# A change to a kernel

A Trainium2 kernel in raw Bass. Each change is traced through the code before it is run; then its result is given, and at the end why.

## The inputs

From the reference program:

~~~python
D_MODEL = 1024
BATCH = 1
SEQ = 512
DEPTH = 2
CHUNK = 64
Q_BLOCK = 128
PLE_DIM = 256
EPS = 1e-6
NEG_INF = -1e30
SGU_WIDTH = 512
SGU_GROUPS = 4
SGU_GROUP_DIM = SGU_WIDTH // SGU_GROUPS
SGU_BLOCK = 128
POOL_WINDOWS = (2, 4, 8, 16)
POOL_WIDTH = 512
POOL_GROUPS = len(POOL_WINDOWS)
POOL_GROUP_DIM = POOL_WIDTH // POOL_GROUPS
MLA_HEADS = 4
MLA_NOPE = 128
MLA_ROPE = 64
MLA_QK = MLA_NOPE + MLA_ROPE
MLA_V = 128
MLA_WIDTH = MLA_HEADS * MLA_V
MLA_Q_RANK = 256
MLA_KV_RANK = 128
ROPE_THETA = 10000.0
SB_HEADS = 4
SB_HEAD_DIM = 128
SB_WIDTH = SB_HEADS * SB_HEAD_DIM
N_BRANCH = 4
IN_SIZES = (SGU_WIDTH, SGU_WIDTH, SGU_WIDTH,
            POOL_WIDTH, POOL_WIDTH,
            MLA_Q_RANK, MLA_KV_RANK, MLA_ROPE, MLA_WIDTH,
            SB_WIDTH, SB_WIDTH, SB_WIDTH, SB_WIDTH,
            N_BRANCH * D_MODEL)
N_IN = sum(IN_SIZES)
kernel_name = 'hybrid_gated_parallel_streaming_block'
~~~

The reference program's inputs, by name, type and shape:

~~~text
x: float32 [1, 512, 1024]
p: float32 [2, 1, 512, 256]
positions: int32 [1, 512]
norm_g: float32 [2, 1024]
w_in: float32 [2, 1024, 9664]
ln_v_g: float32 [2, 512]
ln_v_b: float32 [2, 512]
sgu_w: float32 [2, 4, 128, 128]
sgu_b: float32 [2, 4, 128]
w_a_out: float32 [2, 512, 1024]
pool_w: float32 [2, 4, 128, 128]
pool_scale: float32 [2, 512]
w_b_out: float32 [2, 512, 1024]
cq_norm_g: float32 [2, 256]
w_uq: float32 [2, 256, 768]
ckv_norm_g: float32 [2, 128]
w_ukv: float32 [2, 128, 1024]
q_norm_g: float32 [2, 192]
k_norm_g: float32 [2, 192]
w_c_out: float32 [2, 512, 1024]
w_d_out: float32 [2, 512, 1024]
w_o: float32 [2, 1024, 1024]
w_ple: float32 [2, 256, 1024]
ple_norm_g: float32 [2, 1024]
w_ple_gate: float32 [2, 1024, 1024]
~~~

## The kernel

This version passes the check below. Parts that the changes do not touch are left out, as marked.

~~~python
from contextlib import ExitStack
import numpy as np
import concourse.bass as bass
from concourse import mybir
F32 = mybir.dt.float32
F32R = mybir.dt.float32r
BF16 = mybir.dt.bfloat16
I32 = mybir.dt.int32
ALU = mybir.AluOpType
ACT = mybir.ActivationFunctionType
AXIS_X = mybir.AxisListType.X
P = 128
D_MODEL, SEQ, DEPTH = 1024, 512, 2
# ... lines 14 to 17 left out
ROPE = 64
HALF = ROPE // 2
QK = P + ROPE
EPS = 1e-6
NEG = -1e30
# ... lines 23 to 26 left out
LAT = 448
# ... lines 28 to 40 left out
        names += [f"kq{p}", f"gb{d}", f"yb{2 * p}", f"gb{d + 1}", f"gb{d + 2}", f"yb{2 * p + 1}", f"gb{d + 3}",
                  f"cz{2 * p}", f"cz{2 * p + 1}"]
    names += [f"dv{i}" for i in range(4)] + ["dq0", "dk0", "au0"]
    for n in range(G):
        if n < G - 1:
            names += [f"az{n}", f"dq{n + 1}", f"dk{n + 1}", f"dz{n}", f"au{n + 1}"]
        else:
            names += [f"az{n}", "gc0", "gc1", f"dz{n}"]
    for i in range(KD // 2):
        d, e = 2 * i, 2 * i + 1
        names += ([f"gc{d}", f"gc{e}"] if i else []) + [f"yc{i}", f"ga{d}", f"gd{d}", f"yad{d}", f"ga{e}", f"gd{e}", f"yad{e}"]
    names += [f"wo{d}" for d in range(KD)] + ["ple0", "ple1"] + [f"gate{d}" for d in range(KD)]
    return names
ORDER = chunk_order()
ROWS_BY = "av2"
AT = {name: j for j, name in enumerate(ORDER)}
CHUNKS = len(ORDER)
def columns(*parts):
    made, at = {}, 0
    for name, width in parts:
        made[name] = slice(at, at + width)
        at += width
    return made, at
PC, PARAMS = columns(("norm", KD), ("ple", KD), ("pool", G), ("cq", 2), ("ckv", 1), ("qn", 1), ("qr", 1),
                     ("kn", 1), ("kr", 1))
CC, CONSTS = columns(("ident", P), ("ones", P), ("negtri", P), ("neg_i", P), ("mask_c", P), ("mask_d", P),
                     ("keep", 1), ("inv_edge", G * PAD), ("inv_win", G), ("freq", 1))
SM, SMALL = columns(("v", TB), ("eps_v", TB), ("root", TB), ("r", TB), ("lat_sum", 2 * TB), ("lat_root", 2 * TB),
                    ("lat_inv", 2 * TB), ("bn", 6 * TB), ("mv", 2 * TB), ("ln_root", TB), ("ln_inv", TB),
                    ("kr_sum", TB), ("qk_sum", 16), ("qk_root", 16), ("qk_inv", 16), ("rq", 8), ("neg_rq", 8),
                    ("top", 8), ("bias", 8), ("total", 8), ("inv_total", 8), ("pool_gain", G), ("ln_col", 2 * G))
ROW_AT = {3: 0, 2: 512, 0: 896, 1: 1024}
COL_AT = {0: 0, 1: 512, 3: 896, 2: 1024}
# ... lines 74 to 79 stand in the diff
PI_IN = 3.1415925
ROUND = 12582912.0
def after(n):
    assert n >= 0
    return n + 1
class Steps:
    def __init__(self, done):
        self.done, self.n = done, 0
    def next(self):
        self.n += 1
        return self.n
def build(nc, x_in, p_in, pos_in, w_in, par_in, rows_in, const_in, out):
    ctx = ExitStack()
    with ctx:
        def sb(name, shape, dt=F32):
            return ctx.enter_context(nc.sbuf_tensor(name, shape, dt))
        K = 1024
        CH = 8 * P * 4
        ARENA = 85 * K
        WIDE = G * SEQ
        x = sb("x", [P, KD * SEQ])
        h_hi = sb("h_hi", [P, KD * SEQ], F32R)
        h_lo = sb("h_lo", [P, KD * SEQ], F32R)
        act_at = (nc.sbuf_base + 31) // 32 * 32
        sb("act", [P, 4 * WIDE])
        w_hi_t = [sb(f"w_hi{s}", [P, 8, P], F32R) for s in range(RING)]
        ident = sb("ident", [P, P])
        ones = sb("ones", [P, P])
        ones_r = sb("ones_r", [P, P], F32R)
        mask_d = sb("mask_d", [P, P])
        keep = sb("keep", [P, 1])
        edge = sb("edge", [P, G * PAD])
        cs_tok = sb("cs_tok", [P, TB, 2, HALF])
        gain_row = sb("gain_row", [P, 2, 2, HALF])
        q_cos = sb("q_cos", [P, TB, 2, HALF])
        q_sin = sb("q_sin", [P, TB, 2, HALF])
# ... lines 116 to 146 left out
        lat_t, krs, r_b, n_t, xh = plan(
            58, 79, ("lat_t", [TB, 3 * P], F32), ("krs", [TB, 2, HALF], F32), ("r_b", [SEQ], F32),
# ... lines 149 to 154 left out
        (krr,) = plan(83, 84, ("krr", [TB, 2, HALF], F32))
        pos_i, pos_f, freq = plan(22, 23, ("pos_i", [TB], I32), ("pos_f", [TB], F32), ("freq", [G + 1], F32))
        ang, turns, freq_b = plan(22.5, 24, ("ang", [TB, HALF], F32), ("turns", [TB, HALF], F32), ("freq_b", [P], F32))
        (freq_row,) = plan(21.5, 22, ("freq_row", [HALF], F32))
# ... lines 159 to 165 left out
        k_tok, q_tok, k_rot, q_rot = plan(
            60, 72, ("k_tok", [TB, PAIR, P], F32), ("q_tok", [TB, PAIR, P], F32),
            ("k_rot", [TB, PAIR, 2, HALF], F32), ("q_rot", [TB, PAIR, 2, HALF], F32))
        prob, pt_hi, pt_lo, sz_c, th_b, tmp = plan(
            60, 83, ("prob", [TRI], F32), ("pt_hi", [TRI], F32R), ("pt_lo", [TRI], F32R), ("sz_c", [SEQ], F32),
            ("th_b", [2, SEQ], F32), ("tmp", [SEQ], F32))
        (q_swap,) = plan(81, 83, ("q_swap", [TB, PAIR, 2, HALF], F32))
        (k_swap,) = plan(13, 14, ("k_swap", [TB, 2, HALF], F32))
        d_hi, d_lo = plan(24, 40, ("d_hi", [WIDE], F32R), ("d_lo", [WIDE], F32R))
        dq_hi, dq_lo, dk_hi, dk_lo, z_s, sp, s_hi, s_lo, sz_a, sz_d = plan(
            40, 72, *[(n, [SEQ], F32R) for n in ("dq_hi", "dq_lo", "dk_hi", "dk_lo")],
            ("z_s", [TRI], F32), ("sp", [TRI], F32), ("s_hi", [TRI], F32R), ("s_lo", [TRI], F32R),
            *[(n, [SEQ], F32) for n in ("sz_a", "sz_d")])
        (past,) = plan(72, 77, ("past", [TRI], F32))
        m_hi, m_lo = plan(40, 72, ("m_hi", [KD, SEQ], F32R), ("m_lo", [KD, SEQ], F32R))
        (m_part,) = plan(72, 76, ("m_part", [2, SEQ], F32))
        (th,) = plan(77, 85, ("th", [4, SEQ], F32))
        (e,) = plan(0, 16, ("e", [KD, SEQ], F32))
        p_raw, p_hi = plan(16, 24, ("p_raw", [2, SEQ], F32), ("p_hi", [2, SEQ], F32R))
        (p_lo,) = plan(32, 36, ("p_lo", [2, SEQ], F32R))
        o_acc, o_sq, o_r, o_t = plan(72, 84, ("o_acc", [SEQ], F32), ("o_sq", [2, SEQ], F32), ("o_r", [SEQ], F32),
                                     ("o_t", [2, SEQ], F32))
        o_hi, o_lo = plan(80, 84, ("o_hi", [SEQ], F32R), ("o_lo", [SEQ], F32R))
        ps = ctx.enter_context(nc.psum_tensor("ps", [P, 8 * 512], F32))
        def bank(b, n=512):
            return ps[:, b * 512:b * 512 + n]
        def banks(b, n, width):
            return ps[:, b * 512:(b + n) * 512].rearrange("p (b c) -> p b c", b=n)[:, :, 0:width]
        def sem(name):
            return ctx.enter_context(nc.semaphore(name))
        def sems(names):
            return [sem(n) for n in names.split()]
        x_loaded = [sem(f"x_loaded{d}") for d in range(KD)]
        pos_loaded, par_loaded, const_loaded, rows_loaded, p_loaded, out_stored = sems(
            "pos_loaded par_loaded const_loaded rows_loaded p_loaded out_stored")
        first_hi_made, first_lo_made, last_half = sems("first_hi_made first_lo_made last_half")
        raw_loaded = [sem(f"raw_loaded{s}") for s in range(RING)]
        slot_done = [sem(f"slot_done{s}") for s in range(RING)]
        w_hi_made, w_lo_made, mix_lo_made, mix_hi_kept = sems("w_hi_made w_lo_made mix_lo_made mix_hi_kept")
        dve_step, act_step = sems("dve_step act_step")
        ones_made, consts_made, rope_args, rope_sines, freq_made, freq_ready = sems(
            "ones_made consts_made rope_args rope_sines freq_made freq_ready")
        hx_hi_made, hx_made, n_squared, n_summed, n_total, n_var, n_root, n_diag, rb_ready, rb_made = sems(
            "hx_hi_made hx_made n_squared n_summed n_total n_var n_root n_diag rb_ready rb_made")
        gain_diag, gain_ready, gain_taken, h_scaled, h_hi_made, h_made = sems(
            "gain_diag gain_ready gain_taken h_scaled h_hi_made h_made")
        lat_squared, lat_var, lat_root, lat_scaled, lat_taken, lat_ready, lat_hi_made, lat_made = sems(
            "lat_squared lat_var lat_root lat_scaled lat_taken lat_ready lat_hi_made lat_made")
        ln_var, ln_root, ln_taken, vn_hi_made, ln_made, wsum_ready, off_made = sems(
            "ln_var ln_root ln_taken vn_hi_made ln_made wsum_ready off_made")
        bx_copied, trail_made, v_ready, v_hi_made, v_made = sems("bx_copied trail_made v_ready v_hi_made v_made")
        pool_hi_made, pool_made, p_ready, pooled, bz_tanh, b_made, b_hi_made, act_b_made = sems(
            "pool_hi_made pool_made p_ready pooled bz_tanh b_made b_hi_made act_b_made")
        mix_ready, mix_taken, krr_made = sems("mix_ready mix_taken krr_made")
        k_ready, k_squared, q_squared, q_taken, qk_var, qk_root, k_made, q_rotated = sems(
            "k_ready k_squared q_squared q_taken qk_var qk_root k_made q_rotated")
        t_ready, t_hi_made, t_made = sems("t_ready t_hi_made t_made")
        s_ready, s_max, exp_made, p_made, pt_ready, pt_hi_made, pt_made, oc_ready, oc_gated, oc_hi_made, act_c_made = sems(
            "s_ready s_max exp_made p_made pt_ready pt_hi_made pt_made oc_ready oc_gated oc_hi_made act_c_made")
        gb_tanh, yb_ready, yb_taken, cz_tanh, cz_taken = sems("gb_tanh yb_ready yb_taken cz_tanh cz_taken")
        dv_hi_made, dv_made, dq_made, dk_hi_made, dk_made = sems("dv_hi_made dv_made dq_made dk_hi_made dk_made")
        z_ready, z_masked, z_log, past_made, a_exp, at_ready, a_made, a_split, od_ready, od_gated, od_hi_made, act_d_made = sems(
            "z_ready z_masked z_log past_made a_exp at_ready a_made a_split od_ready od_gated od_hi_made act_d_made")
        az_tanh, az_taken, a_gated, a_hi_made, act_a_made, dz_tanh, dz_taken = sems(
            "az_tanh az_taken a_gated a_hi_made act_a_made dz_tanh dz_taken")
        g_tanh, y_ready, y_taken, m_done = sems("g_tanh y_ready y_taken m_done")
        x_moved, ple_hx_made, o_squared, o_summed, o_split, o_total, o_root, o_inv, p_split = sems(
            "x_moved ple_hx_made o_squared o_summed o_split o_total o_root o_inv p_split")
        e_ready, e_taken, gate_scaled, gate_tanh, x_made = sems("e_ready e_taken gate_scaled gate_tanh x_made")
        block = ctx.enter_context(nc.Block())
        def col(l, name, i=0):
            c = l * PARAMS + PC[name].start + i
            return par[:, c:c + 1]
        def sm(name, i=None, n=1):
            s = SM[name]
            return small[:, s] if i is None else small[:, s.start + i:s.start + i + n]
        def by_head(t, block):
# ... lines 243 to 352 left out
        def _(pool):
            for l in range(DEPTH):
                for name in ORDER:
# ... lines 356 to 361 left out
                        pool.tensor_tensor(w_lo_t[0][:, 0:4, :], w_raw_t[0][:, 0:4, :],
                                           w_hi_t[0][:, 0:4, :].bitcast(F32), ALU.subtract).then_inc(w_lo_made, 1)
                        continue
                    pool.wait_ge(w_hi_made, after(c))
                    if name != "mix":
                        pool.tensor_tensor(w_lo_t[s][:, 0:4, :], w_raw_t[s][:, 0:4, :],
                                           w_hi_t[s][:, 0:4, :].bitcast(F32), ALU.subtract)
                        pool.tensor_tensor(w_lo_t[s][:, 4:8, :], w_raw_t[s][:, 4:8, :],
                                           w_hi_t[s][:, 4:8, :].bitcast(F32), ALU.subtract).then_inc(w_lo_made, 1)
                        continue
                    pool.tensor_tensor(w_lo_t[s][:, 0:n, :], w_raw_t[s][:, 0:n, :], w_hi_t[s][:, 0:n, :].bitcast(F32),
                                       ALU.subtract).then_inc(mix_lo_made, 1)
                    pool.wait_ge(mix_lo_made, after(l))
                    if l == 0:
                        pool.wait_ge(consts_made, after(0))
                    kept = keep[:].unsqueeze(1).broadcast_to([P, G, P // 2])
                    part_hi, part_lo = w_hi_t[s][:, 0:G, 0:P // 2], w_lo_t[s][:, 0:G, 0:P // 2]
                    pool.tensor_tensor(part_hi, part_hi.bitcast(F32), kept, ALU.mult).then_inc(mix_hi_kept, 1)
                    pool.wait_ge(mix_hi_kept, after(l))
                    pool.tensor_tensor(part_lo, part_lo.bitcast(F32), kept, ALU.mult).then_inc(w_lo_made, 1)
        @block.tensor
        def _(pe):
            def chunk(l, name):
                c = number(l, name)
                pe.wait_ge(*low_made(c))
                return w_hi_t[c % RING], w_lo_t[c % RING]
            def mm3(o, a_hi, a_lo, b_hi, b_lo, first=True, last=True, skip=False):
                pe.matmul(o, a_hi, b_hi, start=first, stop=False, skip_group_check=skip)
                pe.matmul(o, a_hi, b_lo, start=False, stop=False, skip_group_check=skip)
                return pe.matmul(o, a_lo, b_hi, start=False, stop=last, skip_group_check=skip)
            def project(l, name, b):
                w_hi, w_lo = chunk(l, name)
                for k in range(KD):
                    last = mm3(bank(b), w_hi[:, k, :], w_lo[:, k, :], tile(h_hi, k), tile(h_lo, k), k == 0,
                               k == KD - 1)
                last.then_inc(done(l, name), 1)
            def project_rows(l, name, i, hi, lo, b, n=SEQ):
                w_hi, w_lo = chunk(l, name)
                v_hi = w_hi[:].rearrange("p (k s) c -> p k (s c)", k=2)
                v_lo = w_lo[:].rearrange("p (k s) c -> p k (s c)", k=2)
                for u in range(2):
                    k = 2 * i + u
                    if name.startswith("lat"):
                        pe.wait_ge(hx_made, after(l * KD + k))
                    for t in range(TB):
                        s = slice(k * SEQ + t * P, k * SEQ + (t + 1) * P)
                        if l and k == 0 and name.startswith("lat"):
                            pe.wait_ge(x_moved, after((l - 1) * KD + 4 + t))
                        last = mm3(bank(b + t, n), hi[:, s], lo[:, s], v_hi[:, u, 0:n], v_lo[:, u, 0:n], k == 0,
                                   k == KD - 1)
                last.then_inc(done(l, name), 1)
            def first_rows(c):
                w_hi, w_lo = w_hi_t[c], w_lo_t[c]
                v_hi = w_hi[:].rearrange("p (k s) c -> p k (s c)", k=2)
                v_lo = w_lo[:].rearrange("p (k s) c -> p k (s c)", k=2)
                for u in range(2):
                    k = 2 * c + u
                    if c == 3 and u:
                        norm_sums(0)
                    at_ = [slice(k * SEQ + t * P, k * SEQ + (t + 1) * P) for t in range(TB)]
                    pe.wait_ge(hx_hi_made, after(k))
                    if c == 0 and u == 0:
                        pe.wait_ge(first_hi_made, after(0))
                    else:
                        pe.wait_ge(w_hi_made, after(c))
                    for t in range(TB):
                        pe.matmul(bank(t, LAT), act_hi[:, at_[t]], v_hi[:, u, 0:LAT], start=k == 0, stop=False)
                    if k == 0:
                        pe.wait_ge(hx_made, after(0))
                        for t in range(TB):
                            pe.matmul(bank(t, LAT), act_lo[:, at_[t]], v_hi[:, u, 0:LAT], start=False, stop=False)
                        pe.wait_ge(w_lo_made, after(0))
                    else:
                        pe.wait_ge(first_lo_made, after(c))
                    for t in range(TB):
                        pe.matmul(bank(t, LAT), act_hi[:, at_[t]], v_lo[:, u, 0:LAT], start=False, stop=False)
                    if k == 0:
                        continue
                    pe.wait_ge(hx_made, after(k))
                    for t in range(TB):
                        last = pe.matmul(bank(t, LAT), act_lo[:, at_[t]], v_hi[:, u, 0:LAT], start=False,
                                         stop=k == KD - 1)
                last.then_inc(done(0, f"lat{c}"), 1)
            def norm_sums(l):
                pe.wait_ge(n_summed, after(l * KD + KD - 1))
                if l == 0:
                    pe.wait_ge(ones_made, after(0))
                else:
                    pe.wait_ge(gate_scaled, after(l * KD - 1))
                for t in range(TB):
                    last = pe.matmul(ps[:, 7 * 512 + t:7 * 512 + t + 1], tile(n_acc, t, P), ones[:, 0:1], start=True,
                                     stop=True)
                last.then_inc(n_total, 1)
            def rope_rows(l):
                pe.wait_ge(gain_diag, after(l))
# ... lines 457 to 465 stand in the diff
                    pe.matmul(ps[:, 7 * 512:7 * 512 + P], ones[:], ones[:], start=True, stop=True)
            def pool_product(l, g, b):
                w_hi, w_lo = w_hi_t[number(l, "vp") % RING], w_lo_t[number(l, "vp") % RING]
                pe.wait_ge(pool_made, after(l * G + 3 - g))
                last = mm3(bank(b), w_hi[:, G + g, :], w_lo[:, G + g, :], pool_hi[g][:], pool_lo[g][:])
                last.then_inc(done(l, "vp") if g == 0 else p_ready, 1)
            def front(l):
                hx_hi, hx_lo = act_hi, act_lo
                for i in range(4):
                    if l == 0:
                        first_rows(i)
                        continue
                    if i == 3:
                        norm_sums(l)
# ... lines 480 to 485 stand in the diff
                pe.matmul(bank(0), ones_r[:], n_hi[:], start=True, stop=False)
                pe.matmul(bank(0), ones_r[:], n_lo[:], start=False, stop=True).then_inc(rb_ready, 1)
                project_rows(l, "av2", 2, hx_hi, hx_lo, 4)
                rope_rows(l)
                project_rows(l, "av3", 3, hx_hi, hx_lo, 4)
                pe.wait_ge(rb_made, after(l))
                pe.wait_ge(gain_taken, after(l))
                for i in (3, 2, 1, 0):
                    w_hi, w_lo = chunk(l, f"bx{i}")
                    for k in range(KD):
                        if i == 3:
                            pe.wait_ge(h_made, after(l * KD + k))
                        last = mm3(bank(i), w_hi[:, k, :], w_lo[:, k, :], tile(h_hi, k), tile(h_lo, k), k == 0,
                                   k == KD - 1)
                    last.then_inc(done(l, f"bx{i}"), 1)
                for u, part in enumerate((2, 0, 1)):
                    pe.wait_ge(ln_taken, after(l * TB + u))
                    for t in range(TB):
                        last = pe.transpose(ps[:, (4 + u) * 512 + t * P:(4 + u) * 512 + (t + 1) * P],
                                            lat_t[:, t, part * P:(part + 1) * P], ident[:])
                    last.then_inc(lat_ready, 1)
                pe.wait_ge(ln_taken, after(l * TB + 3))
                project(l, "bz0", 7)
                w_hi, w_lo = chunk(l, "vp")
                pe.wait_ge(lat_made, after(l * 3))
                for t in range(TB):
                    pe.wait_ge(bx_copied, after(l * G + 3 - t))
                    mm3(bank(t), tile(ckvn_hi, t, P), tile(ckvn_lo, t, P), w_hi[:, 0:G, :],
                        w_lo[:, 0:G, :]).then_inc(v_ready, 1)
                project(l, "bz1", 4)
                pe.wait_ge(lat_made, after(l * 3 + 2))
                for g in reversed(range(G)):
                    if g < 2:
# ... lines 519 to 527 left out
                for g in range(G):
                    if g < 2:
                        pe.wait_ge(pooled, after(l * G + 3 - g))
                    for t in range(TB):
                        last = mm3(ps[:, g * 512 + t * P:g * 512 + (t + 1) * P], vn_hi[:, t, g * P:(g + 1) * P],
# ... lines 533 to 550 left out
            def scores(n):
                for h in range(PAIR):
                    for b in (3, 2, 0, 1):
                        s = 3 * h * 512 + ROW_AT[b]
                        keys = (b + 1) * P
                        mm3(ps[:, s:s + keys], qn_hi[:, h, b * P:keys], qn_lo[:, h, b * P:keys], kn_hi[:, h, 0:keys],
                            kn_lo[:, h, 0:keys], b != 0, False, True)
                for b in (3, 2, 0, 1):
                    keys = (b + 1) * P
                    for q, k in ((qr_hi, kr_hi), (qr_hi, kr_lo), (qr_lo, kr_hi)):
                        for h in range(PAIR):
                            s = 3 * h * 512 + ROW_AT[b]
                            at_ = slice(h * ROPE, (h + 1) * ROPE)
                            last = pe.matmul(ps[:, s:s + keys], q[at_, b * P:keys], k[at_, 0:keys], start=False,
# ... lines 565 to 567 left out
            def to_keys(n, h):
                sc = 3 * h * 512
                pe.wait_ge(p_made, after(n))
                for kb in (0, 1, 3, 2):
                    for qb in range(kb, TB):
                        o = sc + COL_AT[kb] + (qb - kb) * P
                        i = ROW_AT[qb] + kb * P
                        last = pe.transpose(ps[:, o:o + P], prob[:, i:i + P], ident[:])
                last.then_inc(pt_ready, 1)
            def attend(n, head, b):
                pe.wait_ge(pt_made, after(n))
                at_ = (G + head) * SEQ
                for kb in range(TB):
                    c = slice(COL_AT[kb], COL_AT[kb] + SEQ - kb * P)
                    v = slice(at_ + kb * P, at_ + (kb + 1) * P)
                    last = mm3(ps[:, b * 512 + kb * P:(b + 1) * 512], act_hi[:, v], act_lo[:, v], pt_hi[:, c], pt_lo[:, c],
                               kb == 0, kb == TB - 1)
                last.then_inc(oc_ready, 1)
            def pair_c(l, p):
# ... lines 587 to 594 left out
                for t in range(TB):
                    o = ps[:, kb * 512 + t * PAIR * P:kb * 512 + (t + 1) * PAIR * P]
# ... lines 597 to 623 left out
                for b, t_of in enumerate((lambda t: k_tok[:, t, 0, :], lambda t: k_tok[:, t, 1, :],
# ... lines 625 to 630 left out
                    for t in range(TB):
# ... lines 632 to 634 left out
                        last = pe.transpose(ps[:, b * 512 + t * P:b * 512 + (t + 1) * P], i, ident[:])
# ... lines 636 to 650 left out
            def stick_scores(n):
                pe.wait_ge(dq_made, after(n))
                pe.wait_ge(dk_made, after(n))
                for b in (3, 2, 0, 1):
                    s, keys = ROW_AT[b], (b + 1) * P
                    last = mm3(ps[:, s:s + keys], tile(dq_hi, b, P), tile(dq_lo, b, P), dk_hi[:, 0:keys],
# ... lines 657 to 659 left out
            def stick_keys(n):
                pe.wait_ge(a_exp, after(n * 3 + 2))
                for kb in (0, 1, 3, 2):
                    for qb in range(kb, TB):
                        o = COL_AT[kb] + (qb - kb) * P
                        i = ROW_AT[qb] + kb * P
                        last = pe.transpose(ps[:, o:o + P], sp[:, i:i + P], ident[:])
                last.then_inc(at_ready, 1)
            def stick_attend(n, head):
# ... lines 669 to 671 left out
                for kb in range(TB):
                    c = slice(COL_AT[kb], COL_AT[kb] + SEQ - kb * P)
                    v = slice(head * SEQ + kb * P, head * SEQ + (kb + 1) * P)
                    last = mm3(ps[:, 3 * 512 + kb * P:4 * 512], d_hi[:, v], d_lo[:, v], s_hi[:, c], s_lo[:, c],
                               kb == 0, kb == TB - 1)
                last.then_inc(od_ready, 1)
            def branch(l, name, first, hi, lo, at_, b, signal):
                s = number(l, name) % RING
                for k in range(G):
                    c = slice((at_ + k) * SEQ, (at_ + k + 1) * SEQ)
                    last = mm3(bank(b), w_hi_t[s][:, first + k, :], w_lo_t[s][:, first + k, :], hi[:, c], lo[:, c],
                               k == 0, k == G - 1)
                last.then_inc(signal, 1)
            def heads_d(l):
# ... lines 686 to 688 left out
                for i in range(4):
                    project_rows(l, f"dv{i}", i, h_hi, h_lo, 0)
# ... lines 691 to 809 left out
        def _(act):
# ... lines 811 to 839 left out
            def front(l):
# ... lines 841 to 845 left out
                weights_up_to(l, "av1")
# ... lines 847 to 849 left out
                for t in range(TB):
                    act.activation(lat_sq[:, t, 0:2 * P], bank(t, 2 * P), ACT.Square, accum_out=sm("lat_sum", t))
                    last = act.activation(lat_sq[:, t, 2 * P:3 * P], ps[:, t * 512 + 2 * P:t * 512 + 3 * P], ACT.Square,
# ... lines 853 to 859 left out
                act.wait_ge(*end_of(l, "av1"))
# ... lines 861 to 930 left out
                if l == 0:
                    act.wait_ge(rope_args, after(0))
                    act.activation(cs_tok[:, :, 0, :], turns[:], ACT.Sin)
                    act.activation(cs_tok[:, :, 1, :], ang[:], ACT.Sin).then_inc(rope_sines, 1)
# ... lines 935 to 944 left out
            def exponentials(n, h):
                sc = 3 * h * 512
                for k, blocks in enumerate(GROUPS):
                    act.wait_ge(s_max, after(n * 3 + k))
                    for b in blocks:
                        s = slice(ROW_AT[b], ROW_AT[b] + (b + 1) * P)
                        last = act.activation(prob[:, s], ps[:, sc + s.start:sc + s.stop], ACT.Exp,
# ... lines 952 to 954 left out
            def keys_high(n, h):
                act.wait_ge(pt_ready, after(n))
                sc = 3 * h * 512
                for a, b in PIECES:
                    act.activation(pt_hi[:, a:b], ps[:, sc + a:sc + b], ACT.Copy).then_inc(pt_hi_made, 1)
# ... lines 960 to 1019 left out
            def heads_d(l):
# ... lines 1021 to 1032 left out
                for head in range(G):
                    n = l * G + head
                    magnitudes, exps = [], []
                    for k, (a, b) in enumerate(PIECES):
                        act.wait_ge(z_masked, after(n * 3 + k))
                        act.activation(z_s[:, a:b], ps[:, a:b], ACT.Abs).then_inc(act_step, 1)
# ... lines 1039 to 1066 left out
                    for a, b in PIECES:
                        act.activation(s_hi[:, a:b], ps[:, a:b], ACT.Copy).then_inc(a_made, 1)
# ... lines 1069 to 1135 left out
        def _(dve):
            step = Steps(dve_step)
            def settle(op):
                op.then_inc(dve_step, 1)
                dve.wait_ge(dve_step, step.next())
# ... lines 1141 to 1156 left out
            def constants_taken():
                dve.wait_ge(const_loaded, 16)
                dve.tensor_copy(ident[:], c_st[:, CC["ident"]])
# ... lines 1160 to 1163 left out
                settle(dve.tensor_tensor(mask_d[:], c_st[:, CC["mask_d"]], c_st[:, CC["ident"]], ALU.subtract))
                dve.tensor_scalar(mask_d[:], mask_d[:], -1.0, -NEG, ALU.add, ALU.mult).then_inc(consts_made, 1)
                dve.wait_ge(consts_made, after(0))
            def rope_angles():
                settle(dve.tensor_copy(pos_f[:], pos_i[:]))
                full = [P, TB, HALF]
                settle(dve.tensor_tensor(ang[:], over(pos_f[:], full, 2), over(freq_row[:], full, 1), ALU.mult))
                settle(dve.tensor_scalar(turns[:], ang[:], float(1 / (2 * np.pi)), ROUND, ALU.mult, ALU.add))
                settle(dve.tensor_scalar(turns[:], turns[:], ROUND, None, ALU.subtract))
                for part in TWO_PI:
                    settle(dve.scalar_tensor_tensor(ang[:], turns[:], -part, ang[:], ALU.mult, ALU.add))
                settle(dve.tensor_scalar(ang[:], ang[:], PI_IN, -PI_IN, ALU.min, ALU.max))
                settle(dve.scalar_tensor_tensor(turns[:], ang[:], -1.0, ang[:], ALU.mult, ALU.max))
                dve.tensor_scalar(turns[:], turns[:], -1.0, float(np.pi / 2), ALU.mult, ALU.add).then_inc(rope_args, 1)
            dve.memset(eps[:], EPS)
            dve.memset(ones[:], 1.0).then_inc(ones_made, 1)
            dve.wait_ge(ones_made, after(0))
# ... lines 1181 to 1193 left out
            def gain_rows(l):
                dve.tensor_scalar(gain_d[:, 0:ROPE], ident[:, 0:ROPE], col(l, "qr"), None, ALU.mult)
                dve.tensor_scalar(gain_d[:, ROPE:P], ident[:, 0:ROPE], col(l, "kr"), None, ALU.mult).then_inc(
# ... lines 1197 to 1199 left out
            def front(l):
                dve.wait_ge(n_total, after(l))
                dve.tensor_scalar(sm("v"), ps[:, 7 * 512:7 * 512 + TB], 1.0 / D_MODEL, EPS, ALU.mult, ALU.add).then_inc(
                    n_var, 1)
                dve.wait_ge(n_var, after(l))
                dve.tensor_scalar(sm("eps_v"), sm("v"), EPS, None, ALU.mult)
                if l == 0:
                    constants_taken()
                    gain_rows(0)
                    dve.wait_ge(pos_loaded, 16 * (TB + 1))
                    dve.tensor_scalar(freq_b[:], ones[:], freq[:, G:G + 1], None, ALU.mult).then_inc(freq_made, 1)
                dve.wait_ge(n_root, after(l))
                settle(dve.reciprocal(sm("r"), sm("root")))
                settle(dve.tensor_tensor(n_r[:].rearrange("p (t s) -> p t s", t=TB), over(ident[:], [P, TB, P], 1),
                                         over(sm("r"), [P, TB, P], 2), ALU.mult))
                settle(dve.tensor_copy(n_hi[:], n_r[:]))
                low(n_lo[:], n_r[:], n_hi[:]).then_inc(n_diag, 1)
                dve.wait_ge(lat_squared, after(l))
                dve.scalar_tensor_tensor(sm("lat_sum", 0, TB), sm("lat_sum", 0, TB), 1.0 / (2 * P), sm("eps_v"),
                                         ALU.mult, ALU.add)
                dve.scalar_tensor_tensor(sm("lat_sum", TB, TB), sm("lat_sum", TB, TB), 1.0 / P, sm("eps_v"), ALU.mult,
                                         ALU.add).then_inc(lat_var, 1)
                dve.wait_ge(lat_root, after(l))
                settle(dve.reciprocal(sm("lat_inv"), sm("lat_root")))
                lat = banks(0, TB, LAT)
                dve.tensor_tensor(lat_t[:, :, 0:2 * P], lat[:, :, 0:2 * P], over(sm("lat_inv", 0, TB), [P, TB, 2 * P], 2),
                                  ALU.mult)
                dve.tensor_tensor(lat_t[:, :, 2 * P:3 * P], lat[:, :, 2 * P:3 * P],
                                  over(sm("lat_inv", TB, TB), [P, TB, P], 2), ALU.mult)
                dve.tensor_tensor(krs[:].rearrange("p t a c -> p t (a c)"), lat[:, :, 3 * P:LAT],
                                  over(sm("r"), [P, TB, ROPE], 2), ALU.mult).then_inc(lat_taken, 1)
                dve.wait_ge(lat_taken, after(l))
                flat = krs[:].rearrange("p t a c -> p (t a c)")
# ... lines 1233 to 1238 stand in the diff
                        if k > 1:
                            dve.wait_ge(h_made, after(l * KD + k - 2))
                        dve.scalar_tensor_tensor(n_t[:, k % 2, :], tile(x, k), col(l, "norm", k), r_b[:], ALU.mult,
                                                 ALU.mult).then_inc(h_scaled, 1)
                    if k:
# ... lines 1244 to 1252 stand in the diff
                            gain_taken, 1)
                dve.wait_ge(*end_of(l, "av3"))
                for t in range(TB):
                    last = dve.bn_stats(sm("bn", 6 * t, 6), bank(4 + t))
                settle(last)
                for t in range(TB):
                    last = dve.bn_aggr(sm("mv", 2 * t, 2), sm("bn", 6 * t, 6))
                settle(last)
                mv = sm("mv").rearrange("p (t u) -> p t u", u=2)
                dve.tensor_tensor(sm("ln_root"), mv[:, :, 1], sm("eps_v"), ALU.add).then_inc(ln_var, 1)
                dve.wait_ge(ln_root, after(l))
                settle(dve.reciprocal(sm("ln_inv"), sm("ln_root")))
                for t in range(TB):
                    dve.tensor_scalar(xh[:, t, :], bank(4 + t), sm("mv", 2 * t), sm("ln_inv", t), ALU.subtract,
                                      ALU.mult).then_inc(ln_taken, 1)
                def trail(g):
                    w, cur = 2 << g, xb[:, g, :]
                    dve.wait_ge(bx_copied, after(l * G + 3 - g))
                    for s in range(g + 1):
                        o, a, shift = (trail_a, trail_b)[s % 2], PAD - (w - (2 << s)), 1 << s
                        settle(dve.tensor_tensor(o[:, a:WIN], cur[:, a:WIN], cur[:, a - shift:WIN - shift], ALU.add))
                        cur = o
                    settle(dve.tensor_tensor(cur[:, PAD:2 * PAD], cur[:, PAD:2 * PAD], tile(edge, g, PAD), ALU.mult))
                    dve.scalar_tensor_tensor(xb[:, g, PAD:WIN], cur[:, PAD:WIN], 1.0 / w, xb[:, g, PAD:WIN], ALU.mult,
                                             ALU.subtract).then_inc(trail_made, 1)
                    dve.wait_ge(trail_made, after(l * G + 3 - g))
                def pool_split(g):
                    dve.wait_ge(pool_hi_made, after(l * G + 3 - g))
                    low(pool_lo[g][:], xb[:, g, PAD:WIN], pool_hi[g][:]).then_inc(pool_made, 1)
                def norm_low(t):
                    dve.wait_ge(vn_hi_made, after(l * TB + t))
                    low(vn_lo[:, t, :], xh[:, t, :], vn_hi[:, t, :]).then_inc(ln_made, 1)
# ... lines 1285 to 1299 left out
                def rope_tables():
                    dve.wait_ge(h_made, after(l * KD + KD - 1))
                    if l == 0:
                        dve.wait_ge(rope_sines, after(0))
                    cos = cs_tok[:, :, 0, :]
                    sin = cs_tok[:, :, 1, :]
                    full, part = [P, TB, 2, HALF], [P, TB, HALF]
                    dve.tensor_tensor(q_cos[:], over(cos, full, 2), over(gain_row[:, 0], full, 1), ALU.mult)
                    dve.tensor_tensor(q_sin[:, :, 0, :], sin, over(gain_row[:, 0, 0], part, 1), ALU.mult)
                    dve.scalar_tensor_tensor(q_sin[:, :, 1, :], sin, -1.0, over(gain_row[:, 0, 1], part, 1), ALU.mult,
                                             ALU.mult)
                    settle(dve.tensor_tensor(krs[:], krs[:], over(gain_row[:, 1], full, 1), ALU.mult))
                    dve.tensor_tensor(krr[:], krs[:], over(cos, full, 2), ALU.mult)
                    dve.tensor_tensor(k_swap[:, :, 1, :], krs[:, :, 0, :], sin, ALU.mult)
                    settle(dve.scalar_tensor_tensor(k_swap[:, :, 0, :], krs[:, :, 1, :], -1.0, sin, ALU.mult, ALU.mult))
                    dve.tensor_tensor(krr[:], krr[:], k_swap[:], ALU.add).then_inc(krr_made, 1)
                    dve.wait_ge(krr_made, after(l))
                def gate_z(g):
                    dve.wait_ge(bz_tanh, after(l * G + g))
                    o = bank(BZ_BANKS[g])
                    settle(dve.scalar_tensor_tensor(o, tile(sz_b, g), 1.0, o, ALU.add, ALU.mult))
                def gate_p(g):
                    dve.wait_ge(pooled, after(l * G + 3 - g))
                    o = bank(BZ_BANKS[g])
                    dve.tensor_tensor(o, o, tile(pooled_t, g), ALU.mult).then_inc(b_made, 1)
                def b_low(g):
                    dve.wait_ge(b_hi_made, after(l * G + g))
                    low(tile(act_lo, g), bank(BZ_BANKS[g]), tile(act_hi, g)).then_inc(act_b_made, 1)
                pool_split(1)
                pool_split(0)
                for t in range(TB):
                    dve.wait_ge(v_hi_made, after(l * TB + t))
                    low(by_head(act_lo[:, WIDE:2 * WIDE], t), bank(t).rearrange("p (h c) -> p h c", h=G),
                        by_head(act_hi[:, WIDE:2 * WIDE], t)).then_inc(v_made, 1)
                gate_z(0)
                norm_low(2)
                norm_low(3)
                gate_z(1)
                gate_p(0)
# ... lines 1339 to 1349 stand in the diff
                    c = slice(g * P, (g + 1) * P)
                    last = dve.scalar_tensor_tensor(mix_off[:, g, :], bank(5)[:, c], sm("ln_col", G + g), rows[:, c],
# ... lines 1352 to 1357 stand in the diff
                        dve.wait_ge(mix_ready, after(l * (G - 1) + g))
                    else:
                        dve.wait_ge(*end_of(l, "mix"))
                    dve.scalar_tensor_tensor(mix_t[:, g, :].rearrange("p (t s) -> p t s", t=TB),
                                             bank(g).rearrange("p (t s) -> p t s", t=TB), sm("ln_col", g),
                                             over(mix_off[:, g, :], [P, TB, P], 1), ALU.mult, ALU.add).then_inc(
                                                 mix_taken, 1)
                gate_z(3)
                gate_p(3)
                b_low(3)
            def branch_b(l, d, b):
                dve.wait_ge(gb_tanh, after(l * KD + d))
                if d % 2:
                    dve.wait_ge(*end_of(l, f"yb{d // 2}"))
                else:
                    dve.wait_ge(yb_ready, after(l * (KD // 2) + d // 2))
                dve.scalar_tensor_tensor(merged[:, d, :], th_b[:, d % 2, :], 1.0, bank(b), ALU.add, ALU.mult).then_inc(
                    yb_taken, 1)
            def maxima(n, h):
                sc = 3 * h * 512
                for k, blocks in enumerate(GROUPS):
                    dve.wait_ge(s_ready, after((n - h) * 3 + 2 * k + h))
                    for b in blocks:
                        o = sc + ROW_AT[b] + b * P + P // 2
                        last = dve.memset(ps[0:P // 2, o:o + P // 2], NEG)
                    settle(last)
                    for b in blocks:
                        s = sc + ROW_AT[b]
                        settle(dve.tensor_reduce(sm("top", h * TB + b), ps[:, s:s + (b + 1) * P], AXIS_X, ALU.max))
                        last = dve.tensor_tensor(sm("bias", h * TB + b), sm("top", h * TB + b),
                                                 sm("neg_rq", b * PAIR + h), ALU.mult)
                    last.then_inc(s_max, 1)
            def probabilities(n, h):
# ... lines 1391 to 1397 left out
            def keys_low(n, h):
                sc = 3 * h * 512
                for k, (a, b) in enumerate(PIECES):
                    dve.wait_ge(pt_hi_made, after(n * 3 + k))
                    last = low(pt_lo[:, a:b], ps[:, sc + a:sc + b], pt_hi[:, a:b])
# ... lines 1403 to 1412 left out
            def pair_c(l, p):
# ... lines 1414 to 1427 left out
                wide, half = [P, TB, PAIR, ROPE], [P, TB, PAIR, HALF]
# ... lines 1429 to 1431 left out
                dve.tensor_tensor(q_swap[:, :, :, 1, :], q[:, :, :, 0:HALF], over(q_sin[:, :, 0, :], half, 2), ALU.mult)
                settle(dve.tensor_tensor(q_swap[:, :, :, 0, :], q[:, :, :, HALF:ROPE], over(q_sin[:, :, 1, :], half, 2),
# ... lines 1434 to 1475 left out
            def heads_d(l):
# ... lines 1477 to 1482 left out
                for head in range(G):
                    n = l * G + head
                    for k, blocks in enumerate(GROUPS):
                        dve.wait_ge(z_ready, after(n * 3 + k))
                        for b in blocks:
                            own = ps[:, ROW_AT[b] + b * P:ROW_AT[b] + (b + 1) * P]
# ... lines 1489 to 1491 left out
                    for k, (a, b) in enumerate(PIECES):
                        dve.wait_ge(z_log, after(n * 3 + k))
                        settle(dve.scalar_tensor_tensor(sp[:, a:b], ps[:, a:b], 0.0, z_s[:, a:b], ALU.max, ALU.add))
# ... lines 1495 to 1499 left out
                        dve.tensor_tensor(sp[:, a:b], ps[:, a:b], past[:, a:b], ALU.subtract).then_inc(past_made, 1)
# ... lines 1501 to 1511 left out
                    for k, (a, b) in enumerate(PIECES):
                        dve.wait_ge(a_made, after(n * 3 + k))
                        last = low(s_lo[:, a:b], ps[:, a:b], s_hi[:, a:b])
# ... lines 1515 to 1655 left out
def constants():
# ... lines 1657 to 1661 left out
    parts = dict(
        ident=(row == col), ones=np.ones((P, P)), negtri=-1.0 * (row >= col), neg_i=NEG * (row == col),
# ... lines 1664 to 1697 left out
~~~

## The check

Each version is built for the chip and then run in the instruction-level simulator with its race detector on. The run must end, and the outputs must be finite and agree with the reference within bounds. A version can fail by a data race, a semaphore race, a deadlock, NaN or inf, wrong values, a read of memory that it has not written, or a refusal by the build. The simulator fills memory that was never written with NaN and refuses most reads of bytes that still belong to an earlier tile.

## Change 1, to the kernel above

~~~diff
--- before.py
+++ after.py
@@ -74,6 +74,7 @@
 TRI = 1280
 BZ_BANKS, K_BANK, POOL_BANKS = (7, 4, 6, 5), (6, 4), (1, 0, 6, 5)
 MERGE_BANKS = (4, 5, 6, 0, 1, 2, 3, 7)
+FREQ_AT = 2 * 512 + LAT
 PIECES = ((0, 512), (512, 1024), (1024, TRI))
 GROUPS = ((3,), (2, 0), (1,))
 TWO_PI = (6.28125, 0.0019350051879882812, 3.019916050561733e-07)
@@ -457,9 +458,6 @@
                 pe.wait_ge(rows_loaded, (l + 1) * 32)
                 pe.transpose(ps[:, 2 * 512 + P:2 * 512 + P + 2 * G], ln_t[0:2 * G, :], ident[0:2 * G, 0:2 * G])
                 pe.matmul(bank(2, P), ones[:], gain_d[:], start=True, stop=True).then_inc(gain_ready, 1)
-                if l == 0:
-                    pe.wait_ge(freq_made, after(0))
-                    pe.transpose(ps[:, 2 * 512 + 2 * P:2 * 512 + 3 * P], freq_b[:], ident[:]).then_inc(freq_ready, 1)
             def wake():
                 pe.wait_ge(ones_made, after(0))
                 for _ in range(15):
@@ -480,6 +478,10 @@
                     project_rows(l, f"lat{i}", i, hx_hi, hx_lo, 0, LAT)
                 pe.wait_ge(n_var, after(l))
                 project_rows(l, "av0", 0, hx_hi, hx_lo, 4)
+                if l == 0:
+                    pe.wait_ge(freq_made, after(0))
+                    pe.transpose(ps[:, FREQ_AT:FREQ_AT + HALF], freq_b[0:HALF, :], ident[0:HALF, 0:HALF]).then_inc(
+                        freq_ready, 1)
                 project_rows(l, "av1", 1, hx_hi, hx_lo, 4)
                 pe.wait_ge(n_diag, after(l))
                 pe.wait_ge(lat_taken, after(l))
@@ -1233,6 +1235,10 @@
                 settle(dve.tensor_tensor(n_t[:, 0, 0:TB * ROPE], flat, flat, ALU.mult))
                 settle(dve.tensor_reduce(sm("kr_sum"), n_t[:, 0, 0:TB * ROPE].rearrange("p (t c) -> p t c", t=TB),
                                          AXIS_X, ALU.add))
+                if l == 0:
+                    dve.wait_ge(freq_ready, after(0))
+                    settle(dve.tensor_copy(freq_row[:], ps[:, FREQ_AT:FREQ_AT + HALF]))
+                    rope_angles()
                 dve.wait_ge(rb_made, after(l))
                 for k in range(KD + 1):
                     if k < KD:
@@ -1244,9 +1250,6 @@
                         dve.wait_ge(h_hi_made, after(l * KD + k - 1))
                         low(tile(h_lo, k - 1), n_t[:, (k - 1) % 2, :], tile(h_hi, k - 1)).then_inc(h_made, 1)
                     if k == 3:
-                        if l == 0:
-                            dve.wait_ge(freq_ready, after(0))
-                            dve.tensor_copy(freq_row[:], ps[:, 2 * 512 + 2 * P:2 * 512 + 2 * P + HALF])
                         dve.wait_ge(gain_ready, after(l))
                         dve.tensor_copy(sm("ln_col"), ps[:, 2 * 512 + P:2 * 512 + P + 2 * G])
                         dve.tensor_copy(gain_row[:].rearrange("p q a c -> p (q a c)"), bank(2, P)).then_inc(
@@ -1339,11 +1342,6 @@
                 gate_p(1)
                 b_low(0)
                 b_low(1)
-                if l == 0:
-                    rope_angles()
-                gate_z(2)
-                gate_p(2)
-                b_low(2)
                 dve.wait_ge(rows_loaded, (l + 1) * 32)
                 dve.wait_ge(wsum_ready, after(l))
                 for g in range(G):
@@ -1352,6 +1350,9 @@
                                                     ALU.mult, ALU.add)
                 last.then_inc(off_made, 1)
                 dve.wait_ge(off_made, after(l))
+                gate_z(2)
+                gate_p(2)
+                b_low(2)
                 rope_tables()
                 for g in range(G):
                     if g < G - 1:
~~~

### Trace

1. Hunks in order.
   - A new constant `FREQ_AT = 2 * 512 + LAT` is 1024 + 448 = 1472.
   - `rope_rows` loses the `freq_made` wait and the 128-column transpose into bank 2, columns 256 to 383.
   - PE `front` gains, between `av0` and `av1`, a wait on `freq_made` and a transpose to `ps[:, 1472:1504]`, incrementing `freq_ready`.
   - DVE `front` gains, after `kr_sum`, the `freq_ready` wait, the copy into `freq_row` and `rope_angles()`.
   - The `k == 3` block loses its wait and copy.
   - `rope_angles()` leaves its place after `b_low(1)`, and `gate_z(2)`, `gate_p(2)`, `b_low(2)` move behind the `mix_off` loop and `off_made`.

2. Are the operands legal? `freq_b[0:HALF, :]` is [32, 128], the identity is [32, 32], and the output is [128, 32] fp32. Columns 1472 to 1503 lie in bank 2 (1024 to 1535). Row p of `freq_b` is the constant `freq[p]`, so column c of the output holds `freq[c]` on every partition, as before. The copy reads exactly these 32 columns into `freq_row`. Shapes and values agree.

3. Who writes the inputs? DVE runs `constants_taken()`, which copies `ident` and waits `consts_made`, then `gain_rows(0)`, the `pos_loaded` wait, and `freq_b` with `freq_made`. PE waits `after(0)` = 1. That covers `freq_b` and the identity.

4. Can the new waits close a cycle? `freq_made` comes before DVE's `n_root` and `lat_squared` waits, so it needs nothing from `av0` or later. PE then reaches `n_diag` and `lat_taken`, both incremented by DVE before its new `freq_ready` wait. The chain runs freq_made, freq_ready, copy, with no loop. `freq_ready` is raised once and waited once, for l = 0. No hang here.

5. Does the transpose spoil the latent sums? Bank 2 holds the `lat` result for t = 2 in columns 0 to 447. Its last matmul, k = 7, precedes `av0` on PE. A starting transpose clears the written-bits of the bank but leaves other data, as the Trainium skill's PSUM page states. Nothing accumulates there afterwards. The bytes survive.

6. Who else touches bank 2 at that time? After the latent product, ACT runs `act.activation(lat_sq[:, t, 0:2 * P], bank(t, 2 * P), ACT.Square, ...)` and the square of `ps[:, t * 512 + 2 * P:t * 512 + 3 * P]`. At t = 2 these read columns 0 to 383 of bank 2. DVE later reads `lat[:, :, 0:2 * P]`, `2 * P:3 * P` and `3 * P:LAT` from banks 0 to 3, until `lat_taken`. All span all four partition quadrants, as the transpose's output does.

7. Does any wait separate them? Between the last `lat` product and the transpose, PE waits `n_var`, `av0`'s low half, and `freq_made`. `freq_made` precedes `dve.wait_ge(lat_squared, after(l))` in DVE order, and `n_var` is earlier still. `av0`'s weights come before `weights_up_to(l, "av1")` has to finish, and that call stands before the squares. PE waits `lat_taken` only after `av1`. So PE does not wait for the readers.

8. Do the readers wait for PE? DVE reads `lat` after `lat_root` and meets `freq_ready` only after `lat_taken` and the `kr_sum` reduction. ACT's printed `end_of(l, "av1")` wait stands after the squares; lines 847 to 849 are left out. Even if they order ACT against `av0`, the transpose comes after `av0`. The DVE reads depend on ACT through `lat_squared` and `lat_root`, and no printed wait places them behind the transpose. A PE write and ACT or DVE reads of one bank stay unordered.

9. Do disjoint columns excuse it? The same PSUM page says to guard by bank and quadrant, not address: disjoint columns of a bank still collide. The removed code met this, since its transpose followed PE's `lat_taken` wait and DVE awaited `freq_ready` before any bank 2 read at `k == 3`. The grouping of `PIECES` by bank follows the same discipline.

10. A second place: DVE's new `freq_row` copy reads bank 2 after `lat_taken`, while PE's `rope_rows` writes bank 2 columns 0 to 135 after `gain_diag` and `rows_loaded`. No wait ties that write to the copy; only the length of `av2` separates them.

11. Remaining moves. `ang` and `turns` are now written earlier; their arena neighbours are in omitted lines. `rope_args` still precedes ACT's sine reads. The `mix_off` loop reads bank 5 and `gate_z(2)` uses bank 6; the producer of `wsum_ready` is left out, so a cycle there cannot be judged.

12. The bytes and values look right, so wrong numbers or a hang are less likely. The foremost fault is the transpose into bank 2 while ACT and DVE may still read it, met in layer 0. The forecast is a PSUM bank conflict, with residual doubt over how strictly the detector treats disjoint columns.

Verdict before the run: it fails with a data race (chance of passing: 30 in 100).

### Result

The version failed with a data race.

~~~text
PsumBankConflict: PSUM bank conflict (core 0): PE WRITE(ps) and the earlier Activation READ(ps) both use PSUM bank 2, partitions 0-31, and nothing orders them: the earlier instruction is Activation instruction #34 and engine PE is only synchronized with Activation instructions through #26.
Prior Instruction I-8561 : ACT Activation out=[dt.float32@lat_sq_83_set+1024:[[1536, 128], [1, 128]], dt.float32@small_set+22:[[192, 128], [1, 1]]] in=[dt.float32@ps_set+1280:[[4096, 128], [1, 128]], 0, 1, 0] func=ActivationFunctionType.Square 
Current Instruction I-1641 :  PE Matmult wait:S[freq_made]>=1 out=[dt.float32@ps_set+1472:[[4096, 128], [1, 32]]] in=[dt.float32@ident_set:[[128, 32], [1, 32]], dt.float32@freq_b_98_set:[[128, 32], [1, 128]]] start_tensor_calc=True stop_tensor_calc=True is_transpose=True tile_size=(32, 128) tile_position=(0, 0)  update:S[freq_ready]++1
~~~

## Trying a fix

Steps 6 to 8 found it: Activation instruction #34 squares `ps_set+1280`, bank 2; the `ps_set+1472` transpose knows Activation only through #26. It must follow `lat_taken`. Moving `FREQ_AT` to bank 1 also cures step 10, since `h_made` orders the next PE write there after the copy.

~~~diff
--- before.py
+++ after.py
@@ -75,5 +75,5 @@
 BZ_BANKS, K_BANK, POOL_BANKS = (7, 4, 6, 5), (6, 4), (1, 0, 6, 5)
 MERGE_BANKS = (4, 5, 6, 0, 1, 2, 3, 7)
-FREQ_AT = 2 * 512 + LAT
+FREQ_AT = 512 + LAT
 PIECES = ((0, 512), (512, 1024), (1024, TRI))
 GROUPS = ((3,), (2, 0), (1,))
@@ -479,11 +479,11 @@
                 pe.wait_ge(n_var, after(l))
                 project_rows(l, "av0", 0, hx_hi, hx_lo, 4)
+                project_rows(l, "av1", 1, hx_hi, hx_lo, 4)
+                pe.wait_ge(n_diag, after(l))
+                pe.wait_ge(lat_taken, after(l))
                 if l == 0:
                     pe.wait_ge(freq_made, after(0))
                     pe.transpose(ps[:, FREQ_AT:FREQ_AT + HALF], freq_b[0:HALF, :], ident[0:HALF, 0:HALF]).then_inc(
                         freq_ready, 1)
-                project_rows(l, "av1", 1, hx_hi, hx_lo, 4)
-                pe.wait_ge(n_diag, after(l))
-                pe.wait_ge(lat_taken, after(l))
                 pe.matmul(bank(0), ones_r[:], n_hi[:], start=True, stop=False)
                 pe.matmul(bank(0), ones_r[:], n_lo[:], start=False, stop=True).then_inc(rb_ready, 1)
~~~

`lat_taken` follows the DVE reads and, through `lat_squared`, the Activation squares, so the transpose meets no open reader. DVE raises `lat_taken` before it awaits `freq_ready`, so no cycle forms. Bank 1 is next written by `bx1`, after `h_made`, hence after the settled copy. Doubt remains over the earlier `ang` and `turns` writes beside left-out arena neighbours, and over the moved `mix_off` loop, whose `wsum_ready` producer is left out. Chance of passing: 77 in 100.

The patched version passed the check.

The run confirms that the detector now finds no unordered access; the patched version was not run on a chip. The patch cures the fault. It gives up issuing the transpose between `av0` and `av1`: it now stands after `lat_taken`. The earlier DVE angles and the moved `mix_off` loop stay. The order behind `lat_squared` rests on an increment in left-out lines. No run tested the move to bank 1 alone.

## Why change 1 failed

The rule that decides is the Trainium skill's PSUM page: guard by bank and quadrant, not by address. A wait on the write's input, here `freq_made`, does not by itself order the write against the other readers of the bank.

Before the change PE issued this transpose after its `lat_taken` wait and `av2`, which protected the reads.

A chip would be harmed if the accesses overlap: the page gives `PSUM_COLLISION` and mostly wrong data for colliding readers.

The trace in hindsight. The forecast was right. Steps 6 to 8 decided it, and they hold. The result settles step 12's "residual doubt over how strictly the detector treats disjoint columns": disjoint columns of one bank were refused. Step 8 set lines 847 to 849 aside soundly. Step 10's second place, the copy against `rope_rows`, was not reported; the patched version takes the pair off one bank, and `bx1` writes bank 1 only behind `h_made`. Step 11 left open the arena neighbours and the producer of `wsum_ready`; the patched version keeps those DVE moves and passed.

To carry over. When a PSUM write is moved earlier into spare columns of a bank, check that every other engine's access to that bank on the same quadrants, read or write, is ordered before or after it; a wait on the write's input does not by itself show that.
